# A change to a kernel

A Trainium2 kernel in Tile. Each change is traced through the code before it is run; then its result is given, and at the end why.

## The inputs

From the reference program:

~~~python
D_MODEL = 2048
BATCH = 1
SEQ = 256
DEPTH = 2
DEC_BATCH = 8
DEC_SEQ = 4
PAST_LEN = 2048
PAGE_SIZE = 128
S5_WIDTH = D_MODEL // 2
CONV_WIDTH = D_MODEL - S5_WIDTH
S5_GROUP_CH = 16
S5_GROUPS = S5_WIDTH // S5_GROUP_CH
S5_STATE = 64
IN_COLS = S5_WIDTH + 2 * CONV_WIDTH
CONV_K = 31
D_FF = (11 * D_MODEL) // 4
FFN_K = 3
PE_DIM = 256
LN_EPS = 1e-5
DT_MIN = 1e-3
DT_MAX = 1e-1
ALPHA = (2.0 * DEPTH) ** 0.25
BETA = (8.0 * DEPTH) ** -0.25
kernel_name = "hymba_s5_conformer_convffn_deepnorm_step"
~~~

The reference program's inputs, by name, type and shape:

~~~text
x_prompt: float32 [1, 256, 2048]
x_sample: float32 [8, 4, 2048]
state_s5_re: float32 [2, 8, 64, 64]
state_s5_im: float32 [2, 8, 64, 64]
cache_conv: float32 [2, 8, 30, 1024]
cache_ffn_conv: float32 [2, 8, 2, 11264]
p_prompt: float32 [2, 1, 256, 256]
p_sample: float32 [2, 8, 4, 256]
w_in: float32 [2, 2048, 3072]
s5_lam_re: float32 [2, 64, 64]
s5_lam_im: float32 [2, 64, 64]
s5_log_dt: float32 [2, 64]
s5_b_re: float32 [2, 64, 64, 16]
s5_b_im: float32 [2, 64, 64, 16]
s5_c_re: float32 [2, 64, 16, 64]
s5_c_im: float32 [2, 64, 16, 64]
s5_d: float32 [2, 64, 16]
s5_w_glu: float32 [2, 1024, 1024]
conv_w: float32 [2, 31, 1024]
conv_b: float32 [2, 1024]
conv_ln_g: float32 [2, 1024]
conv_ln_b: float32 [2, 1024]
w_out: float32 [2, 2048, 2048]
ln1_g: float32 [2, 2048]
ln1_b: float32 [2, 2048]
ffn_w_up: float32 [2, 2048, 11264]
ffn_conv_w: float32 [2, 3, 11264]
ffn_conv_b: float32 [2, 11264]
ffn_w_down: float32 [2, 5632, 2048]
ln2_g: float32 [2, 2048]
ln2_b: float32 [2, 2048]
pe_w: float32 [2, 256, 2048]
pe_w_gate: float32 [2, 2048, 2048]
ln3_g: float32 [2, 2048]
ln3_b: float32 [2, 2048]
~~~

## The kernel

This version passes the check below. Parts that the changes do not touch are left out, as marked.

~~~python
from contextlib import ExitStack
import concourse.bass as bass
import concourse.tile as tile
from concourse import mybir
from concourse.masks import make_identity
F32 = mybir.dt.float32
F32R = mybir.dt.float32r
I32 = mybir.dt.int32
AF = mybir.ActivationFunctionType
OP = mybir.AluOpType
P = 128
DM = 2048
KD = DM // P
SEQ = 256
NB = 8
NT = 4
TOK = SEQ + NB * NT
DEPTH = 2
GROUPS = 64
ST = 64
CIN = 16
NPAIR = GROUPS // 2
S5C = 8
CVC = 8
CK = 31
FF = 44
FH = (15, 15, 14)
# ... lines 28 to 32 left out
CBW = CW + NB * CS
STW = CBW - 3
EW = 2 + SEQ + NB * 6
TG = TOK // 3
STEP = 4
NCH = TOK // STEP
UB = 8
SB = 8
SPLIT_AHEAD = 2
RAW_BUFS = 4
SUB_BUFS = 5
LO_BUFS = 4
RATE = (1.05, 0.9)
SETUP_RATE = 3
BANK = 1400.0
TICK = 2
U_LAG = 8000.0
BACK_LAG = 7000.0
LOAD_LAG = 8000.0
PS_LAG = 1500.0
PJ_LAG = 6000.0
Q_LAG = 3000.0
W1 = 8
MEAN = 4
B_LAG = 6000.0
M0_LAG = 8000.0
# ... lines 59 to 64 stand in the diff
NATIVE = 10
G_CUT = (32, 40, 64, 64)
U_AT = {1: [4], 2: [5], 3: [6], 4: [7]}
PRM = {}
_o = 0
for _n, _w in (("ln1_g", 16), ("ln1_b", 16), ("ln2_g", 16), ("ln2_b", 16),
               ("conv_b", 8), ("conv_ln_g", 8), ("conv_ln_b", 8), ("s5_d", 8),
               ("ffn_conv_w0", 88), ("ffn_conv_w1", 88), ("ffn_conv_w2", 88), ("ffn_conv_b", 88)):
    PRM[_n] = _o
    _o += _w
NPRM = _o
NMIX = PRM["ffn_conv_w0"]
EPARTS = ((0, 1), (2, 3, 4, 5), (6, 7), (8, 9), (10, 11, 12, 13), (14, 15))
def _order(mat, ms, ks, g):
    ms, ks = list(ms), list(ks)
    out = [(mat, k, m) for k in ks for m in ms[:g]]
    for m in ms[g:]:
        out += [(mat, k, m) for k in ks]
    return out
def layer_phases():
    ph = [("u0", _order("w_in", range(4), range(KD), 4))]
    for j in range(CVC):
        ph.append((f"p{j}", _order("w_in", [8 + j, 16 + j], range(KD), 0)))
        if j in U_AT:
            ph.append((f"v{j}", _order("w_in", U_AT[j], range(KD), 0)))
    ph.append(("g", _order("s5_w_glu", range(8), range(8), 4)))
    ph.append(("o", _order("w_out", range(KD), range(KD), 5)))
    for z, ms in enumerate(EPARTS[:3]):
        ph.append((f"e{z}", _order("pe_w", ms, range(PEK), 0)))
    j0 = 0
    for h, n in enumerate(FH):
        ms = [m for j in range(j0, j0 + n) for m in (j, FF + j)]
        ph.append((f"up{h}", _order("ffn_w_up", ms, range(KD), 5 if h == 0 else 0)))
# ... lines 98 to 101 left out
        ph.append((f"dn{h}", dn))
        j0 += n
    for z, ms in enumerate(EPARTS[3:]):
        ph.append((f"e{3 + z}", _order("pe_w", ms, range(PEK), 0)))
    ph.append(("pg", _order("pe_w_gate", range(KD), range(KD), 5)))
    return ph
PHASES = layer_phases()
NBLK = sum(len(b) for _, b in PHASES)
NUNIT = NBLK // UB
# ... lines 111 to 130 left out
class Core:
    def __init__(self, tc, a, ctx):
# ... lines 133 to 142 left out
        self.pos = 0
# ... lines 144 to 150 left out
    def stream_dma(self, upto):
        upto = min(upto, self.nblk // UB - 1)
        while self.next_dma <= upto:
            u = self.next_dma
            t = self.wp.tile([P, UB * P], F32, tag="wraw", name="wraw", bufs=RAW_BUFS)
            self.nc.sync.dma_start(t, self.a["wts"][u])
            self.raw[u] = t
            self.next_dma += 1
    def stream_hi(self, upto):
        upto = min(upto, self.nblk // SB - 1)
        while self.next_hi <= upto:
            s = self.next_hi
            if s < NATIVE:
                self.stream_dma(s)
                self.sub[s] = [self.raw.pop(s)]
# ... lines 166 to 169 left out
            hi = self.wp.tile([P, SB * P], F32R, tag="whi", name="whi", bufs=SUB_BUFS)
            self.nc.scalar.activation(hi, self.raw[s], AF.Copy)
            self.sub[s] = [hi]
            self.next_hi += 1
    def stream_lo(self, upto):
        upto = min(upto, self.nblk // SB - 1)
        while self.next_lo <= upto:
# ... lines 177 to 181 left out
            lo = self.wp.tile([P, SB * P], F32R, tag="wlo", name="wlo", bufs=LO_BUFS)
            self.V.tensor_tensor(lo, self.raw.pop(s), self.sub[s][0].bitcast(F32), OP.subtract)
            self.sub[s].append(lo)
            self.next_lo += 1
            self.freed.append((s + RAW_BUFS, self.dve_c + FREE_LAG))
    def next_block(self):
        s, o = divmod(self.pos, SB)
        if o == 0:
# ... lines 190 to 193 left out
            self.sub.pop(s - 1, None)
# ... lines 195 to 198 left out
        self.pos += 1
        return [w[:, o * P:(o + 1) * P] for w in self.sub[s]]
    def start(self, gen, rate):
        b = [gen, rate, 0.0]
        self.bg.append(b)
        return b
    def defer(self, n, fn):
        self.late.append([n, fn])
    def at(self, ns, fn):
        self.timed.append((self.pe_t + ns, fn))
# ... lines 209 to 213 left out
    def flush(self):
        while self.late:
            self.late.pop(0)[1]()
    def tick(self):
        for x in self.late:
            x[0] -= 1
        while self.late and self.late[0][0] <= 0:
            self.late.pop(0)[1]()
        while self.freed and self.freed[0][1] <= self.pe_t:
            self.stream_dma(self.freed.pop(0)[0])
# ... lines 224 to 266 left out
    def pipeline(self, n, stages):
        last = max(d for d, _ in stages)
        for t in range(n + last):
            for d, f in stages:
                if 0 <= t - d < n:
                    f(t - d)
            if t >= last:
                yield
    def lazy(self, gen):
        self.lz, self.lz_n = gen, 0
    def need(self, k):
        while self.lz is not None and self.lz_n <= k + LOOK:
            try:
                next(self.lz)
                self.lz_n += 1
            except StopIteration:
                self.lz = None
    def acc_tile(self):
        while self.evq and self.evq[0][0] <= self.acc_n - 5:
            self.evict()
        self.acc_n += 1
        return self.ps.tile([P, 512], F32, tag="acc", name="acc", bufs=5)
    def evict(self):
        self.evq.pop(0)[1]()
        self.ev_pos = self.pos
    def sums(self, blocks):
        tot = {}
        for _, k, m in blocks:
            tot[m] = tot.get(m, 0) + 1
        return tot, {m: 0 for m in tot}, {}
# ... lines 297 to 306 stand in the diff
            if m not in accs:
                if wide and len(accs) == 4:
                    accs[m] = (1 << 30, self.ps.tile([P, 512], F32, tag="one", name="acc5", bufs=1))
                else:
                    t = self.acc_tile()
                    accs[m] = (self.acc_n, t)
            out = accs[m][1][:, :TOK]
            n = seen[m]
            first, last = n == 0, n == tot[m] - 1
            if len(w) == 1:
                self.pe_t += 485.0
                nc.tensor.matmul(out, w[0], self.x32[k], start=first, stop=last)
            else:
# ... lines 320 to 328 stand in the diff
            seen[m] += 1
            if last:
                a, t = accs.pop(m)
                self.evq.append((a, lambda m=m, t=t: evac(m, t[:, :TOK])))
            if self.evq and self.pos - self.ev_pos >= EV_GAP:
                self.evict()
        while self.evq:
            self.evict()
    def strips(self, out, w, x, start, stop):
        for b in range(4):
            c = slice(32 * b, 32 * b + 32)
            self.nc.tensor.matmul(out[c], w[:, c], x, start=start, stop=stop, tile_position=(0, 32 * b))
    def ln_begin(self, n):
        return {"n": n, "i": 0}
    def ln_tile(self, tag, bufs=1):
        return self.lp.tile([P, TOK], F32, tag=tag, name=tag, bufs=bufs)
    def ln_banks(self, st, n):
        if st["n"] != DM:
            return [self.acc_tile() for _ in range(n)]
        t = self.ps.tile([P, 2, 512], F32, tag="two", name="lnp", bufs=1)
        return [t[:, i] for i in range(n)]
    def ln_acc(self, st, v, last=False):
        nc = self.nc
        i = st["i"]
        st["i"] += 1
        if i == 0:
            def mean():
                cps = self.ln_banks(st, 1)[0]
                nc.tensor.matmul(cps[:, :TOK], self.ones_d, v, start=True, stop=True)
                st["c"], st["s1"], st["s2"] = self.ln_tile("ln_c"), self.ln_tile("ln_s1"), self.ln_tile("ln_s2")
                nc.scalar.activation(st["c"], cps[:, :TOK], AF.Copy, scale=float(DM) / P)
                st["v0"] = v
            def first():
                self.V.tensor_tensor(v, v, st["c"], OP.subtract)
                nc.scalar.activation(st["s2"], v, AF.Square)
            self.defer(st.get("mean", 2) if st["n"] == DM else MEAN, mean)
            self.defer(2, first)
            return
        def shift():
            if not (last and st.get("pre")):
                self.V.tensor_tensor(v, v, st["c"], OP.subtract)
            st["q"] = self.ln_tile("ln_q", 1)
            nc.scalar.activation(st["q"], v, AF.Square)
        def add():
            if last:
                st["tail"] = (v, st["q"])
                return
            self.V.tensor_tensor(st["s1"], st["v0"] if i == 1 else st["s1"], v, OP.add)
            self.V.tensor_tensor(st["s2"], st["s2"], st["q"], OP.add)
        self.defer(1, shift)
        self.defer(2, add)
    def ln_pre(self, st, v, scale=1.0):
        def pre():
# ... lines 382 to 388 stand in the diff
        V = self.V
        full, col = self.ones_d, self.ones_d[:, 0:1]
        mul = float(DM) / st["n"]
        self.flush()
        b0, b1 = self.ln_banks(st, 2)
        tail = st["tail"]
        st["md"], st["r"] = b1[:, :TOK], b0[:, 8:8 + TOK]
        def stats(k, i, v):
            for z in range(3):
                nc.tensor.matmul(b0[:TG, 3 * i + z:3 * i + z + 1], v[:, TG * z:TG * z + TG], col,
                                 start=(k + i + z == 0), stop=(k + i + z == 4))
        stats(0, 0, st["s1"])
        stats(0, 1, st["s2"])
        nc.tensor.matmul(b1[:, :TOK], full, st["s1"], start=True, stop=False)
        fill(0)
        if ahead:
            self.stream_lo(self.pos // SB + SPLIT_AHEAD + 1)
        stats(1, 0, tail[0])
        nc.tensor.matmul(b1[:, :TOK], full, tail[0], start=False, stop=True)
        stats(1, 1, tail[1])
# ... lines 409 to 418 stand in the diff
        V.tensor_scalar(yi, q.bitcast(I32), 1, None, op0=OP.logical_shift_right)
        V.tensor_scalar(yi, yi, -1.0, 1597463007.0, op0=OP.mult, op1=OP.add)
        y = yi.bitcast(F32)
        V.tensor_tensor(t, y, y, OP.mult)
        V.tensor_tensor(t, t, q, OP.mult)
        V.tensor_scalar(w, t, 0.375, -1.25, op0=OP.mult, op1=OP.add)
        V.tensor_tensor(t, t, w, OP.mult)
        V.scalar_tensor_tensor(w, t, 1.875, y, op0=OP.add, op1=OP.mult)
        V.tensor_tensor(t, w, w, OP.mult)
        V.scalar_tensor_tensor(t, t, 0.5, q, op0=OP.mult, op1=OP.mult)
        V.scalar_tensor_tensor(w, t, 1.5, w, op0=OP.subtract, op1=OP.mult)
        y = w
        dg = self.ln_tile("ln_q")[:TG].rearrange("p (z t) -> p z t", z=3)
        V.scalar_tensor_tensor(dg, self.ident[:TG, :TG].rearrange("p (o t) -> p o t", o=1).to_broadcast([TG, 3, TG]),
                               -float(DM), y.rearrange("p (z o) -> p z o", o=1).to_broadcast([TG, 3, TG]),
                               op0=OP.mult, op1=OP.mult)
        for f in subs:
            f()
        fill(1)
        nc.tensor.matmul(b0[:, 8:8 + TOK], self.ones_d[:TG], dg.rearrange("p z t -> p (z t)"),
                         start=True, stop=True)
        if keep:
            t2 = self.ln_tile("ln_s2")
            nc.scalar.activation(t2, st["r"], AF.Copy)
            st["r"] = t2
    def ln_sub(self, st, v):
        nc = self.nc
        self.V.tensor_tensor(v, v, st["md"], OP.subtract)
    def ln_scale(self, st, v):
        t = self.ln_tile("ln_d", 2)
        self.V.tensor_tensor(t, v, st["r"], OP.mult)
        return t
    def split_hi(self, k, src, scale=1.0):
        self.nc.scalar.activation(self.xh[k], src, AF.Copy, scale=scale)
    def split_lo(self, k, src, scale=1.0):
        if scale == 1.0:
            self.V.tensor_tensor(self.xl[k], src, self.xh[k].bitcast(F32), OP.subtract)
        else:
            self.V.scalar_tensor_tensor(self.xl[k], src, scale, self.xh[k].bitcast(F32),
                                                op0=OP.mult, op1=OP.subtract)
    def split_x(self, k, src, scale=1.0):
        self.split_hi(k, src, scale)
        self.split_lo(k, src, scale)
    def xs(self, k):
        self.need(k)
        return self.xh[k], self.xl[k]
    def prm(self, name, i):
        if name in ("ln3_g", "ln3_b"):
# ... lines 467 to 471 left out
    def ln_layer(self, st, which, fill=None):
        nc = self.nc
        early = 3
        self.ln_finish(st, fill, subs=[lambda m=m: self.ln_sub(st, self.x32[m]) for m in range(early)])
        gb = [(self.prm(f"ln{which}_g", m), self.prm(f"ln{which}_b", m)) for m in range(KD)]
        def norm(m):
            t = self.ln_scale(st, self.x32[m])
            g, b = gb[m]
            nc.scalar.activation(self.xh[m], t, AF.Identity, bias=b, scale=g)
            nc.scalar.activation(self.x32[m], t, AF.Identity, bias=b, scale=g)
        def low(m):
            self.V.tensor_tensor(self.xl[m], self.x32[m], self.xh[m].bitcast(F32), OP.subtract)
        norm(0)
        if fill:
            fill(2)
        self.lazy(self.pipeline(KD, ((2, lambda m: m and norm(m)), (3, low),
                                     (0, lambda m: m < early or self.ln_sub(st, self.x32[m])))))
        self.need(-LOOK)
    def setup(self, mp):
# ... lines 491 to 493 left out
        room = [(self.stack_tile(mp).rearrange("p s w -> p (s w)"), 4 * STW // C)]
        room += [(self.sm[n].rearrange("p q i m -> p (q i m)"), k) for n, k in (("e", 16), ("o", 13))]
        used = [0]
        def tl(w=C):
            k = -(-w // C)
            while used[0] + k > room[0][1]:
                room.pop(0)
# ... lines 501 to 519 left out
        w = [tl() for _ in range(5)]
# ... lines 521 to 527 left out
        thl, t1, t2, f = tl(), tl(), tl(), tl()
        thr = mp.tile([P, C], F32R, tag="yw", name="thr", bufs=1)
# ... lines 530 to 532 left out
        V.tensor_scalar(t1, thh, C1, None, op0=OP.mult)
        V.tensor_scalar(t2, t1, MG, -MG, op0=OP.add, op1=OP.add)
        V.tensor_tensor(t1, t1, t2, OP.subtract)
# ... lines 536 to 538 left out
        V.tensor_tensor(f, t1, t2, OP.add)
# ... lines 540 to 542 left out
        V.tensor_scalar(t1, f, 4294967296.0, None, op0=OP.mult)
        V.tensor_copy(self.fint, t1)
        sn, sh, cm, cs = tl(), tl(), tl(), tl()
        yield None
        nc.scalar.activation(sn, f, AF.Sin, scale=6.283185307179586)
        nc.scalar.activation(sh, f, AF.Sin, scale=3.141592653589793)
# ... lines 549 to 557 left out
        V.tensor_tensor(t1, li, li, OP.mult)
        V.tensor_tensor(den, den, t1, OP.add)
# ... lines 560 to 572 left out
        V.tensor_tensor(t1, a1i, li, OP.mult)
        V.tensor_tensor(qr, qr, t1, OP.add)
        V.tensor_tensor(qr, qr, den, OP.mult)
        V.tensor_tensor(qi, a1i, lr, OP.mult)
        V.tensor_tensor(t1, nr, li, OP.mult)
        V.tensor_tensor(qi, qi, t1, OP.subtract)
# ... lines 579 to 582 left out
        u1 = [tl(3 * C).rearrange("p (k c) -> p k c", k=3) for _ in range(2)]
        qs = [tl(4 * C).rearrange("p (k c) -> p k c", k=4) for _ in range(2)]
        def cmul(o, x, y, n):
            w = [u[:, :n] for u in u1]
            y = [v.rearrange("p (k c) -> p k c", k=1).to_broadcast([P, n, C]) for v in y]
# ... lines 588 to 599 left out
        for _ in range(W1):
            yield None
        tp = self.ps.tile([P, 512], F32, tag="one", name="tp", bufs=1)
# ... lines 603 to 616 left out
    def wait(self, ns):
        t = self.pe_t + ns
        for _ in range(40):
# ... lines 620 to 626 left out
    def stack_tile(self, mp, j=0):
        if j % 2:
            return self.big_tile().bitcast(F32).rearrange("p (s w) -> p s w", s=4)
        return mp.tile([P, 4, STW], F32, tag="stack", name="stack", bufs=1)
# ... lines 631 to 648 left out
    def s5_into(self, m, bt, qb):
        V = self.V
        shp = [P, 4, 2, ST]
        V.tensor_tensor(m, qb, bt[:, :, 0:1].to_broadcast(shp), OP.mult)
        V.tensor_tensor(qb, qb, bt[:, :, 1:2].to_broadcast(shp), OP.mult)
# ... lines 654 to 657 left out
    def s5_out(self, l, c, cc, bc, pw, bs, work):
        nc, V = self.nc, self.V
        sl = slice(l * NPAIR + 4 * c, l * NPAIR + 4 * c + 4)
        shp = [P, 4, 4, 2 * CIN]
        m1, m2 = work(shp), work(shp)
        cb = cc.rearrange("p q i o -> p q (i o)").rearrange("p q (k w) -> p q k w", k=1).to_broadcast(shp)
        ap = [self.aP[:, i, :, sl].rearrange("p k q -> p q k").rearrange("p q (k o) -> p q k o", o=1)
              .to_broadcast(shp) for i in range(2)]
# ... lines 666 to 671 left out
        nc.scalar.activation(pw[:, :, 0, 0], cc[:, :, 0], AF.Copy)
        nc.scalar.activation(pw[:, :, 1, 0], cc[:, :, 1], AF.Copy, scale=-1.0)
        yield 1.0
        shp = [P, 4, 2 * CIN]
        s1, s2 = work(shp), work(shp)
        bb = bc.rearrange("p q i o -> p q (i o)")
        qq = [self.q[:, i, sl].rearrange("p (q o) -> p q o", o=1).to_broadcast(shp) for i in range(2)]
# ... lines 679 to 685 left out
    def s5_steps(self, bs, pw, kp):
        nc = self.nc
        kps = self.ps.tile([P, 512], F32, tag="one", name="kps", bufs=1)
# ... lines 689 to 695 left out
        for g in range(2):
            nc.scalar.activation(kp[:, 3:7, g], kv, AF.Copy, scale=self.mask2[:, g:g + 1])
    def s5_early(self, l, pool):
        nc, V, eng = self.nc, self.V, self.nc.sync
        def once(n, shp):
            return pool.tile(shp, F32, name=n, tag=n, bufs=1)
# ... lines 702 to 707 left out
        def work(shp):
            n = 1
            for d in shp[1:]:
                n *= d
            t = pool.tile([P, 512], F32, tag="sw", name="sw", bufs=3)[:, :n]
            if len(shp) == 3:
                return t.rearrange("p (a b) -> p a b", b=shp[2])
            return t.rearrange("p (a b c) -> p a b c", b=shp[2], c=shp[3])
        for c in range(S5C):
# ... lines 717 to 722 left out
            ed, od, kd = [self.dp.tile(shp, F32, tag=f"{n}_d{c}", name=f"{n}_d{c}", bufs=1) for n, shp in (
# ... lines 724 to 732 left out
            k0 = kp[:, 3].rearrange("p g o -> p (g o)")
            V.scalar_tensor_tensor(k0, self.eye, sd[:, c:c + 1], k0, op0=OP.mult, op1=OP.add)
# ... lines 735 to 738 left out
    def s5(self, l, mp):
# ... lines 740 to 742 left out
        def once(n, shp):
            return mp.tile(shp, F32, name=n, tag=n, bufs=1)
# ... lines 745 to 760 left out
        def work(shp):
            while finals:
                finals.pop(0)()
            n = 1
            for d in shp[1:]:
                n *= d
            t = mp.tile([P, 2 * N4], F32, tag="sw", name="sw", bufs=4)[:, :n]
            if len(shp) == 3:
                return t.rearrange("p (a b) -> p a b", b=shp[2])
            return t.rearrange("p (a b c) -> p a b c", b=shp[2], c=shp[3])
        def initial():
            hw = mp.tile([P, NPAIR, NB], F32, name="hw", tag="yw")
            shp = [P, NPAIR, NB]
            sl = slice(l * NPAIR, (l + 1) * NPAIR)
            ar, ai = [self.aP[:, i, 3, sl].rearrange("p (c o) -> p c o", o=1).to_broadcast(shp) for i in range(2)]
# ... lines 776 to 782 left out
        def load_e(c, eng, bt=None):
            if early:
                e = mp.tile([P, 4, 2, ST], F32, name="sbt", tag="sbt", bufs=1)
                eng.dma_start(e, early[c][0])
                return (e,)
            bt = bt or self.s5_load(l, c, mp, eng, "b")
            return bt, self.s5_load(l, c, mp, eng, "q")
# ... lines 790 to 794 left out
        def load_o(c, eng):
            if early:
                o = mp.tile([P, 4, 2, 4, CIN], F32, name="sqb", tag="sqb", bufs=1)
# ... lines 798 to 800 left out
            return self.s5_load(l, c, mp, eng, "o")
        def load_u(c):
            us = mp.tile([P, 4, NCH], F32, name="ust", tag="ust", bufs=2)
# ... lines 804 to 807 left out
        def make_e(c, bt, qb=None):
# ... lines 809 to 814 left out
            for g in range(2):
                nc.scalar.activation(ef[:, :, g * ST:(g + 1) * ST], mf, AF.Copy, scale=self.mask2[:, g:g + 1])
        def make_o(c, cc, bc=None):
            if early:
                pk = cc
            else:
# ... lines 821 to 828 left out
                k0 = kp[:, 3].rearrange("p g o -> p (g o)")
                V.scalar_tensor_tensor(k0, self.eye, self.prm("s5_d", c), k0, op0=OP.mult, op1=OP.add)
# ... lines 831 to 837 left out
            for g in range(2):
                h = slice(g * ST, (g + 1) * ST)
                nc.scalar.activation(of[h, :, :, g], pf[h], AF.Copy)
# ... lines 841 to 847 left out
        def tables(c):
            tb = mp.tile([P, 2, N4], I32, tag="stb", name="stb", bufs=1)
            shp = [P, 4, NCH]
            f = self.fint[:, cols(c)].rearrange("p (q o) -> p q o", o=1).to_broadcast(shp)
            n = self.tix.rearrange("p (o n) -> p o n", o=1).to_broadcast(shp)
            tv = tb.rearrange("p k (q n) -> p k q n", n=NCH)
            G.tensor_tensor(tv[:, 1], n, f, OP.mult)
            G.tensor_tensor(tb[:, 0], tb[:, 1], self.quart.to_broadcast([P, N4]), OP.add)
            m = self.mag[:, cols(c)].rearrange("p (q o) -> p q o", o=1).to_broadcast(shp)
            k = self.keep.rearrange("p (o n) -> p o n", o=1).to_broadcast(shp)
# ... lines 858 to 860 left out
            self.at(2500.0, lambda: nc.scalar.activation(f, tb, AF.Sin, scale=6.283185307179586 / 4294967296.0))
            return f
        def inject(us):
            v = self.ps.tile([P, 2, 512], F32, tag="two", name="bu", bufs=1)
# ... lines 865 to 869 left out
        def scan(c, v, tb):
            shp = [P, 2, N4]
            cosb, sinb = [tb[:, k:k + 1].to_broadcast(shp) for k in range(2)]
            A, B = work(shp), work(shp)
# ... lines 874 to 901 left out
            finals.append(final)
        def project(c, us):
            y = self.ps.tile([P, 512], F32, tag="one", name="y", bufs=1)
# ... lines 905 to 911 left out
        def gelu(c, y):
            y5 = mp.tile([P, N4], F32, tag="y5", name="y5", bufs=1)
            w = mp.tile([P, N4], F32, tag="yw", name="yw", bufs=1)
            nc.scalar.activation(w, y[:, :N4], AF.Square)
            nc.scalar.activation(y5, y[:, :N4], AF.Copy)
            self.at(PS_LAG + 1000.0, lambda: state.update(y=False))
            nc.scalar.activation(w, w, AF.Identity, bias=1.0, scale=0.044715)
            yield from self.wait(1500.0)
            V.tensor_tensor(w, w, y5, OP.mult)
            nc.scalar.activation(w, w, AF.Tanh, scale=0.7978845608028654)
# ... lines 922 to 927 left out
            def back():
                for q in range(4):
                    nc.sync.dma_start(u[32 * q:32 * q + 32], dv[:, :, q])
                self.gdone.append((c, self.pe_t + LOAD_LAG))
# ... lines 932 to 936 left out
        def prep():
# ... lines 938 to 944 left out
            for c in range(S5C):
# ... lines 946 to 949 left out
                if c + 1 < S5C:
                    self.at(B_LAG, lambda: nxt.append(load_e(c + 1, nc.sync)))
                yield from make_o(c, *go)
                if c + 1 < S5C:
# ... lines 954 to 956 left out
                    ge = nxt.pop()
                    yield from self.wait(3000.0)
            self.rate = RATE[l]
        def main():
# ... lines 961 to 965 left out
            for c in range(S5C):
# ... lines 967 to 975 left out
                streams.insert(0, tail(c, us.pop(c)))
# ... lines 977 to 983 left out
        def tail(c, us):
            yield from self.wait(PJ_LAG)
            while finals:
                finals.pop(0)()
# ... lines 988 to 996 left out
        bt0 = None if early else self.s5_load(l, 0, mp, nc.gpsimd, "b")
        if l:
            G.tensor_copy(kp[:, 0, 0, 0:1], self.x32[0][:, 0:1])
        G.memset(bs, 0.0)
        G.memset(kp[:, 0:3], 0.0)
        G.memset(H[:, :, :, 0:1], 0.0)
        if l == 0:
            self.rate = SETUP_RATE
            yield from self.setup(mp)
        us, ready = {}, set()
        streams = [loads(), prep(), main()]
        yield from self.among(streams)
        nc.gpsimd.dma_start(a["fin"][l], fin)
    def mixer(self, l, ph):
        nc, a = self.nc, self.a
        V = self.V
        with self.tc.tile_pool(name="mx", bufs=1) as mp:
            self.u32 = [mp.tile([P, TOK], F32, name=f"u32_{c}", tag=f"u32_{c}") for c in range(S5C)]
            cvo = [mp.tile([P, TOK], F32, name=f"cvo_{c}", tag=f"cvo_{c}") for c in range(CVC)]
            self.u_d, self.gdone = {}, []
            scan = self.scan = self.start(self.s5(l, mp), 0.0)
            def ev_u(m, acc):
                t = self.u32[m].rearrange("p (s n) -> p s n", s=STEP)
                nc.scalar.activation(t, acc.rearrange("p (n s) -> p s n", s=STEP), AF.Copy)
                d = self.dp.tile([P, STEP, NCH], F32, tag=f"u_d{m}", name=f"u_d{m}", bufs=1)
                nc.gpsimd.dma_start(d, t)
# ... lines 1023 to 1032 stand in the diff
                def back(eng):
                    for s in range(4):
                        eng.dma_start(out[32 * s:32 * s + 32], d[:, s:s + STW].rearrange("(b c) w -> c b w", b=4))
                back(nc.gpsimd if j < CVC - 1 else nc.sync)
                nc.gpsimd.dma_start(a["convo"][l, j], d)
                stacks[j] = out
            def window(t, b, off):
                w = t[:, b, off:off + (NB - 1) * CS + NT]
                return bass.AP(tensor=w.tensor, offset=w.offset, ap=[list(w.ap[0]), [CS, NB], [1, NT]])
            gsplit = set()
            def split_g(force=False, n=S5C):
                while n and self.gdone and (force or self.gdone[0][1] <= self.pe_t):
                    c = self.gdone.pop(0)[0]
                    self.split_x(8 + c, self.u32[c])
                    gsplit.add(c)
                    n -= 1
            def conv(j):
                st, cw = stacks.pop(j), cws.pop(j)
                o = self.acc_tile()
                for k in range(8):
                    self.tick()
                    self.pe_t += 500.0
                    if j == CVC - 3 and k >= 4:
                        split_g(n=1)
                    for b in range(4):
                        nc.tensor.matmul(o[32 * b:32 * b + 32, :SEQ], cw[:, b, k], st[:, b, 4 * k:4 * k + SEQ],
                                         start=(k == 0), stop=False, tile_position=(0, 32 * b))
                    for b in range(4):
                        nc.tensor.matmul(o[32 * b:32 * b + 32, SEQ:TOK], cw[:, b, k], window(st, b, CW + 4 * k),
# ... lines 1062 to 1067 stand in the diff
                d = self.dp.tile([P, CBW], F32, tag="cb_d", name="cb_d", bufs=2)
                cbuf[j] = (cb, d)
                part = {}
                def ev(m, acc):
                    t = mp.tile([P, TOK], F32, tag="cvt", name="cvt", bufs=3)
                    if m < 16:
                        nc.scalar.activation(t, acc, AF.Copy, scale=0.5)
                        part["v"] = t
                        return
                    nc.scalar.activation(t, acc, AF.Tanh, scale=0.5)
                    v = part["v"]
                    def glu():
                        V.scalar_tensor_tensor(cb[:, 30:30 + SEQ], t[:, :SEQ], 1.0, v[:, :SEQ],
                                               op0=OP.add, op1=OP.mult)
                        new = cb[:, CW:].rearrange("p (b t) -> p b t", t=CS)[:, :, CK - 1:CK - 1 + NT]
                        V.scalar_tensor_tensor(new, t[:, SEQ:].rearrange("p (b t) -> p b t", t=NT), 1.0,
                                               v[:, SEQ:].rearrange("p (b t) -> p b t", t=NT),
                                               op0=OP.add, op1=OP.mult)
                        nc.gpsimd.dma_start(d, cb)
                        part["done"] = True
                    self.defer(2, glu)
                self.run(ph[f"p{j}"], self.xs, ev)
                if j > 1:
                    conv(j - 2)
                if j:
                    taps(j - 1)
                while "done" not in part:
                    self.late.pop(0)[1]()
# ... lines 1096 to 1098 left out
            def xs_g(k):
# ... lines 1100 to 1104 left out
                return self.xh[8 + k], self.xl[8 + k]
            def ev_g(m, acc):
                t = mp.tile([P, TOK], F32, tag="cvt", name="gt", bufs=3)
                nc.scalar.activation(t, acc, AF.Tanh, scale=0.25)
                w = mp.tile([P, TOK], F32, tag="cvt", name="gt", bufs=3)
# ... lines 1110 to 1115 left out
            conv(CVC - 2)
            taps(CVC - 1)
            self.run(ph["g"][G_CUT[0] - 12:G_CUT[0]], xs_g, ev_g, sums)
            self.finish(scan)
            conv(CVC - 1)
            def fill(z):
                self.run(ph["g"][G_CUT[z]:G_CUT[z + 1]], xs_g, ev_g, sums)
            fill(0)
            self.flush()
            self.ln_finish(cst, lambda z: z and fill(z), keep=True)
            th = {}
            def c_norm(j):
                t = self.ln_scale(cst, cvo[j])
                nc.scalar.activation(cvo[j], t, AF.Identity, bias=self.prm("conv_ln_b", j),
                                     scale=self.prm("conv_ln_g", j))
                nc.scalar.activation(t, cvo[j], AF.Tanh, scale=0.5)
                th[j] = t
            def c_silu(j):
                V.scalar_tensor_tensor(cvo[j], th.pop(j), 1.0, cvo[j], op0=OP.add, op1=OP.mult)
                self.split_hi(8 + j, cvo[j], 0.5)
            self.lazy(self.pipeline(CVC, ((0, lambda j: self.ln_sub(cst, cvo[j])), (1, c_norm), (2, c_silu),
                                          (3, lambda j: self.split_lo(8 + j, cvo[j], 0.5)))))
            if G_CUT[2] < G_CUT[3]:
                fill(2)
            self.load_p(l, mp)
            st = self.ln_begin(DM)
            def xs_o(k):
                self.need(min(k - 3, 7) - LOOK)
                return self.xh[k], self.xl[k]
# ... lines 1145 to 1152 left out
    def load_p(self, l, mp):
# ... lines 1154 to 1157 left out
        p32 = mp.tile([P, PEK, TOK], F32, name="p32", tag="sw", bufs=4)
        nc.sync.dma_start(p32, self.a["pt"][l])
        nc.scalar.activation(self.phi, p32, AF.Copy)
        self.V.tensor_tensor(self.plo, p32, self.phi.bitcast(F32), OP.subtract)
    def embed_part(self, ph, z, e):
        self.run(ph[f"e{z}"], lambda k: (self.phi[:, k], self.plo[:, k]),
                 lambda m, acc: self.nc.scalar.activation(e[m % 8], acc, AF.Copy, scale=0.5))
    def ffn(self, l, ph, st, e8):
        nc, a = self.nc, self.a
        V = self.V
        with self.tc.tile_pool(name="ff", bufs=1) as fp:
# ... lines 1169 to 1181 left out
            def ev_up(m, acc):
# ... lines 1183 to 1188 left out
                nc.scalar.activation(e[:, 2:2 + SEQ], acc[:, :SEQ], AF.Copy)
                nc.scalar.activation(es[:, :, 2:6], acc[:, SEQ:].rearrange("p (b t) -> p b t", t=NT), AF.Copy)
                o = fp.tile([P, EW], F32, tag="fo", name="fo", bufs=3)
                w = EW - 2
                nc.scalar.activation(o[:, :w], e[:, 2:EW], AF.Identity,
                                     bias=self.prm("ffn_conv_b", m), scale=self.prm("ffn_conv_w2", m))
# ... lines 1195 to 1203 left out
                g = half.pop(j)
                th = fp.tile([P, EW], F32, tag="fth", name="fth", bufs=3)
                nc.scalar.activation(th[:, :w], g[:, :w], AF.Tanh, scale=0.5)
# ... lines 1207 to 1212 left out
                nc.scalar.activation(hh[i], h, AF.Copy, scale=0.5)
# ... lines 1214 to 1218 left out
            def ev_dn(m, acc):
                V.tensor_tensor(self.x32[m], self.x32[m], acc, OP.add)
                if last:
# ... lines 1222 to 1225 left out
            for h, n in enumerate(FH):
                last = h == len(FH) - 1
# ... lines 1228 to 1235 left out
                if last and l + 1 < DEPTH:
# ... lines 1237 to 1242 left out
    def embed(self, l, ph, st, e8):
        nc, a = self.nc, self.a
        V = self.V
        with self.tc.tile_pool(name="pg", bufs=1) as ep:
            e = e8 + [ep.tile([P, TOK], F32, name=f"e{m}", tag=f"e{m}") for m in range(8, KD)]
            self.ln_layer(st, 2, lambda z: self.embed_part(ph, 3 + z, e[8:]))
            st3 = self.ln_begin(DM)
            st3["mean"] = 4
            def ev(m, acc):
                t = ep.tile([P, TOK], F32, tag="et", name="et", bufs=2)
                nc.scalar.activation(t, acc, AF.Tanh, scale=0.5)
                V.scalar_tensor_tensor(t, t, 1.0, e[m], op0=OP.add, op1=OP.mult)
                V.scalar_tensor_tensor(self.x32[m], self.x32[m], 1.0 if m == KD - 1 else ALPHA, t,
                                       op0=OP.mult, op1=OP.add)
                self.ln_acc(st3, self.x32[m], m == KD - 1)
                if m == 6:
                    self.ln_pre(st3, self.x32[KD - 1], ALPHA)
            self.run(ph["pg"], self.xs, ev, wide=True)
        if l + 1 < DEPTH:
            self.ln_layer(st3, 3)
            return
        own = (0, 1, 2, 7, 10, 13)
        led = [m for m in range(KD) if m not in own]
        shifted, x = {}, self.x32
        def shift(m):
            t = self.acc_tile()[:, :TOK]
            nc.tensor.matmul(t, self.ident, x[m], start=True, stop=False)
            nc.tensor.matmul(t, self.ident, st3["nm"], start=False, stop=True)
# ... lines 1271 to 1282 stand in the diff
            if m in own:
                if m > own[2]:
                    self.ln_sub(st3, x[m])
                V.tensor_tensor(x[m], x[m], r if m > own[2] else st3["r"], OP.mult)
            else:
                V.tensor_tensor(x[m], shifted.pop(m), r, OP.mult)
            while rest and len(shifted) < 5:
                shift(rest.pop(0))
            g, b = self.prm("ln3_g", m), self.prm("ln3_b", m)
            if m in (5, 9, 12):
# ... lines 1293 to 1299 stand in the diff
        self.pp = ctx.enter_context(tc.tile_pool(name="pp", bufs=1))
        self.wp = ctx.enter_context(tc.tile_pool(name="wp", bufs=1))
        self.lp = ctx.enter_context(tc.tile_pool(name="lp", bufs=1))
        self.ps = ctx.enter_context(tc.tile_pool(name="ps", bufs=1, space=bass.MemoryType.PSUM))
        self.dp = ctx.enter_context(tc.tile_pool(name="dp", bufs=1, space=bass.MemoryType.DRAM))
        pp = self.pp
        self.x32 = [pp.tile([P, TOK], F32, name=f"x32_{k}") for k in range(KD)]
        self.xh = [pp.tile([P, TOK], F32R, name=f"xh_{k}") for k in range(KD)]
        self.xl = [pp.tile([P, TOK], F32R, name=f"xl_{k}") for k in range(KD)]
        self.ones_d = pp.tile([P, P], F32, name="ones_d")
        self.ident = pp.tile([P, P], F32, name="ident")
        self.quart = pp.tile([P, 1], I32, name="quart")
        self.tix = pp.tile([P, NCH], I32, name="tix")
        self.keep = pp.tile([P, NCH], F32, name="keep")
        self.eye = pp.tile([P, 32], F32, name="eye")
        for k in range(KD):
            nc.sync.dma_start(self.x32[k], a["xt"][k])
            if k % 2 and k < 2 * RAW_BUFS:
                self.stream_dma(k // 2)
        nc.vector.memset(self.ones_d, 1.0 / DM)
        warm = self.lp.tile([P, 1], F32, tag="warm", name="warm", bufs=1)
        nc.scalar.activation(warm, self.ones_d[:, 0:1], AF.Silu)
        make_identity(nc, self.ident)
        nc.gpsimd.memset(self.quart, 1 << 30)
        e = SEQ // STEP
        nc.gpsimd.iota(self.tix[:, :e], pattern=[[STEP, e]], base=0, channel_multiplier=0)
        nc.gpsimd.memset(self.tix[:, e:], 0)
        nc.gpsimd.memset(self.keep, 0.0)
        nc.gpsimd.memset(self.keep[:, 1:e], 1.0)
        nc.gpsimd.tensor_tensor(self.eye, self.ident[:, 0:32], self.ident[:, 32:64], OP.add)
        for k in (64, 96):
            nc.gpsimd.tensor_tensor(self.eye, self.eye, self.ident[:, k:k + 32], OP.add)
# ... lines 1332 to 1344 left out
        for l in range(DEPTH):
# ... lines 1346 to 1349 left out
            with tc.tile_pool(name="e8", bufs=1) as ep:
# ... lines 1351 to 1353 left out
        assert self.pos == self.nblk
# ... lines 1355 to 1357 left out
def _pack(inp):
    import numpy as np
    f = {k: np.asarray(v, dtype=np.float32) for k, v in inp.items()}
    o = {}
    wts = np.empty((DEPTH, NUNIT, P, UB, P), np.float32)
    seq = [b for _, bl in PHASES for b in bl]
    for mat in sorted({b[0] for b in seq}):
        idx = np.array([i for i, b in enumerate(seq) if b[0] == mat])
        ks = np.array([seq[i][1] for i in idx])
        ms = np.array([seq[i][2] for i in idx])
        for l in range(DEPTH):
            w = f[mat][l]
            w = w.reshape(w.shape[0] // P, P, w.shape[1] // P, P).transpose(0, 2, 1, 3)
            wts[l, idx // UB, :, idx % UB, :] = w[ks, ms]
    o["wts"] = wts.reshape(DEPTH * NUNIT, P, UB * P)
    def feat(xp, xs):
        x = np.concatenate([xp.reshape(SEQ, -1), xs.reshape(NB * NT, -1)], 0)
        return np.ascontiguousarray(x.T)
    o["xt"] = feat(f["x_prompt"], f["x_sample"]).reshape(KD, P, TOK)
    o["pt"] = np.stack([feat(f["p_prompt"][l], f["p_sample"][l]).reshape(PEK, P, TOK).transpose(1, 0, 2)
                        for l in range(DEPTH)])
    prm = np.zeros((DEPTH, P, NPRM), np.float32)
    for l in range(DEPTH):
        def put(name, v):
            v = v.reshape(-1, P).T
            prm[l, :, PRM[name]:PRM[name] + v.shape[1]] = v
        for n in ("ln1_g", "ln1_b", "ln2_g", "ln2_b", "conv_b", "conv_ln_g", "conv_ln_b",
                  "ffn_conv_b", "s5_d"):
            put(n, f[n][l])
        for t in range(3):
            put(f"ffn_conv_w{t}", f["ffn_conv_w"][l, t])
    o["prm"] = prm
    o["ln3"] = np.stack([f[n].reshape(DEPTH, KD, P) for n in ("ln3_g", "ln3_b")], 1).transpose(3, 0, 1, 2)
    def st(v):
        return v.reshape(DEPTH, NPAIR, 2, ST).transpose(2, 3, 0, 1).reshape(P, DEPTH * NPAIR)
    ld = np.broadcast_to(f["s5_log_dt"][..., None], (DEPTH, GROUPS, ST))
    o["s5par"] = np.stack([st(f["s5_lam_re"]), st(f["s5_lam_im"]), st(ld)], 1)
    b = np.stack([f[n].reshape(DEPTH, S5C, 4, 2, ST, CIN) for n in ("s5_b_re", "s5_b_im")], 4)
    b = b.transpose(0, 1, 3, 6, 2, 4, 5).reshape(DEPTH, S5C, 1, 32, 4, 2, ST)
    o["s5b"] = np.broadcast_to(b, (DEPTH, S5C, 4, 32, 4, 2, ST)).reshape(DEPTH, S5C, P, 4, 2, ST)
    def by_state(names, order):
        v = np.stack([f[n].transpose(order).reshape(DEPTH, NPAIR, 2, ST, CIN) for n in names], 2)
        return v.transpose(0, 3, 4, 1, 2, 5).reshape(DEPTH, P, NPAIR, 2, CIN)
    o["s5bs"] = by_state(("s5_b_re", "s5_b_im"), (0, 1, 2, 3))
# ... lines 1402 to 1414 stand in the diff
        cv[..., CW + b * CS:CW + b * CS + CK - 1] = cc[:, :, :, b]
    o["convi"] = cv
    o["ffni"] = f["cache_ffn_conv"].reshape(DEPTH, NB, 2, 2, FF, P).transpose(0, 5, 4, 3, 1, 2)
    m2 = np.zeros((P, 2), np.float32)
    for g in range(8):
        m2[g * CIN:(g + 1) * CIN, g % 2] = 1.0
    o["mask2"] = m2
    return {k: np.ascontiguousarray(v) for k, v in o.items()}
OUTS = {
    "y": (KD, P, TOK),
    "fin": (DEPTH, P, NPAIR, 2, 9),
    "convo": (DEPTH, CVC, P, CBW),
    "ffno": (DEPTH, P, FF, 2, 9, 2),
}
def _unpack(r):
    import numpy as np
    y = r["y"].reshape(DM, TOK)
    yp = np.ascontiguousarray(y[:, :SEQ].T).reshape(1, SEQ, DM)
    ys = np.ascontiguousarray(y[:, SEQ:].T).reshape(NB, NT, DM)
    fin = r["fin"].reshape(DEPTH, 2, ST, NPAIR, 2, 9).transpose(4, 0, 5, 3, 1, 2)
    fin = np.ascontiguousarray(fin).reshape(2, DEPTH, 9, GROUPS, ST)
    co = r["convo"]
    cp = np.ascontiguousarray(co[..., SEQ:SEQ + CK - 1].transpose(0, 3, 1, 2)).reshape(DEPTH, 1, CK - 1, CVC * P)
    cs = co[..., CW:].reshape(DEPTH, CVC, P, NB, CS)[..., NT:NT + CK - 1]
    cs = np.ascontiguousarray(cs.transpose(0, 3, 4, 1, 2)).reshape(DEPTH, NB, CK - 1, CVC * P)
    ff = np.ascontiguousarray(r["ffno"].transpose(0, 4, 5, 3, 2, 1)).reshape(DEPTH, 9, 2, 2 * FF * P)
# ... lines 1441 to 1457 left out
~~~

## The check

Each version is built for the chip and then run in the instruction-level simulator with its race detector on. The run must end, and the outputs must be finite and agree with the reference within bounds. A version can fail by a data race, a semaphore race, a deadlock, NaN or inf, wrong values, a read of memory that it has not written, or a refusal by the build. The simulator fills memory that was never written with NaN and refuses most reads of bytes that still belong to an earlier tile. Tile gives a tile its slot at its first write; tiles of one tag take their slots in the order in which the code first writes them, while other ready work may be reordered; a deadlock over slots is found when the kernel is built.

## Change 1, to the kernel above

~~~diff
--- before.py
+++ after.py
@@ -59,6 +59,7 @@
 L0_LAG = 4000.0
 LOOK = 1
 FREE_LAG = 500.0
+LATE_LOW = 2
 EARLY_LAG = 7000.0
 EARLY_RATE = 0.5
 EV_GAP = 10
@@ -297,10 +298,12 @@
     def run(self, blocks, xs, evac, sums=None, wide=False):
         nc = self.nc
         tot, seen, accs = sums or self.sums(blocks)
-        k0, pend = blocks[0][1], []
+        lead, pend = [], []
         for _, k, m in blocks:
-            if pend and k != k0:
-                for out, w, xl in pend:
+            if k not in lead and len(lead) < LATE_LOW:
+                lead.append(k)
+            if pend and (k not in lead or seen[m] == tot[m] - 1 or self.pos // SB > pend[0][0] + 1):
+                for _, out, w, xl in pend:
                     nc.tensor.matmul(out, w, xl, start=False, stop=False)
                 pend = []
             w = self.next_block()
@@ -320,9 +323,9 @@
                 xh, xl = xs(k)
                 self.pe_t += 400.0
                 nc.tensor.matmul(out, w[0], xh, start=first, stop=False)
-                if k == k0 and not last and (pend or not seen[m]):
+                if k in lead and not last and (pend or not seen[m]):
                     nc.tensor.matmul(out, w[1], xh, start=False, stop=False)
-                    pend.append((out, w[0], xl))
+                    pend.append(((self.pos - 1) // SB, out, w[0], xl))
                 else:
                     nc.tensor.matmul(out, w[0], xl, start=False, stop=False)
                     nc.tensor.matmul(out, w[1], xh, start=False, stop=last)
@@ -382,7 +385,7 @@
             st["pre"] = True
             self.V.scalar_tensor_tensor(v, v, scale, st["c"], op0=OP.mult, op1=OP.subtract)
         self.defer(3, pre)
-    def ln_finish(self, st, fill=None, keep=False, subs=()):
+    def ln_finish(self, st, fill=None, keep=False, subs=(), neg=False):
         nc = self.nc
         ahead = fill and st["n"] == DM
         fill = fill or (lambda i: None)
@@ -409,10 +412,12 @@
         q, t, w = [self.lp.tile([TG, 3], F32, tag=f"ln_n{k}", name=f"ln_n{k}", bufs=1) for k in range(3)]
         e = self.lp.tile([TG, 6], F32, tag="ln_ne", name="ln_ne", bufs=1)
         yi = self.lp.tile([TG, 3], I32, tag="ln_ni", name="ln_ni", bufs=1)
-        if keep:
-            t1 = self.ln_tile("ln_s1")
-            nc.scalar.activation(t1, st["md"], AF.Copy, scale=mul)
-            st["md"] = t1
+        t1 = self.ln_tile("ln_s1")
+        nc.scalar.activation(t1, st["md"], AF.Copy, scale=mul)
+        if neg:
+            st["nm"] = self.ln_tile("ln_c")
+            nc.scalar.activation(st["nm"], st["md"], AF.Copy, scale=-1.0)
+        st["md"] = t1
         V.tensor_scalar(e, b0[:TG, 0:6], mul, None, op0=OP.mult)
         V.tensor_tensor(q, e[:, 0:3], e[:, 0:3], OP.mult)
         V.scalar_tensor_tensor(q, e[:, 3:6], EPS, q, op0=OP.add, op1=OP.subtract)
@@ -1023,10 +1028,18 @@
                 self.u_d[m] = (d, self.pe_t + U_LAG)
             self.run(ph["u0"], self.xs, ev_u)
             cst = self.ln_begin(CVC * P)
-            stacks, cbuf, cws = {}, {}, {}
+            stacks, cbuf, cws, wts = {}, {}, {}, {}
+            def load_w(j):
+                wts[j] = mp.tile([P, 32], F32, tag="cwt", name="cwt", bufs=2)
+                nc.sync.dma_start(wts[j], a["convt"][l, j])
             def taps(j):
+                if j + 1 < CVC:
+                    load_w(j + 1)
                 cws[j] = mp.tile([P, 4, 8, 32], F32, tag="cw", name="cw", bufs=1)
-                nc.gpsimd.dma_start(cws[j], a["convw"][l, j])
+                shp = [P, 32, 32]
+                nc.gpsimd.tensor_tensor(cws[j].rearrange("p b k o -> p (b k) o"),
+                                        wts.pop(j).rearrange("p (w o) -> p w o", o=1).to_broadcast(shp),
+                                        self.eye.rearrange("p (w o) -> p w o", w=1).to_broadcast(shp), OP.mult)
             def stack(j):
                 cb, d = cbuf.pop(j)
                 out = self.stack_tile(mp, j)
@@ -1062,6 +1075,7 @@
                                          start=False, stop=(k == 7), tile_position=(0, 32 * b))
                 nc.scalar.activation(cvo[j], o[:, :TOK], AF.Identity, bias=self.prm("conv_b", j))
                 self.ln_acc(cst, cvo[j], j == CVC - 1)
+            load_w(0)
             for j in range(CVC):
                 cb = mp.tile([P, CBW], F32, tag="cbuf", name="cbuf", bufs=1)
                 nc.gpsimd.dma_start(cb, a["convi"][l, j])
@@ -1271,12 +1285,10 @@
             shifted[m] = t
         def fill(z):
             if z == 1:
-                st3["nm"] = self.ln_tile("ln_c")
-                nc.scalar.activation(st3["nm"], st3["md"], AF.Copy, scale=-1.0)
                 for m in led[:3]:
                     shift(m)
-        self.ln_finish(st3, fill, subs=[lambda m=m: self.ln_sub(st3, x[m]) for m in own[:3]])
-        r = self.ln_tile("ln_s1")
+        self.ln_finish(st3, fill, subs=[lambda m=m: self.ln_sub(st3, x[m]) for m in own[:3]], neg=True)
+        r = self.ln_tile("ln_s2")
         nc.scalar.activation(r, st3["r"], AF.Copy)
         rest = led[3:]
         for m in range(KD):
@@ -1293,7 +1305,7 @@
                 V.tensor_scalar(x[m], x[m], g, b, op0=OP.mult, op1=OP.add)
             else:
                 nc.scalar.activation(x[m], x[m], AF.Identity, bias=b, scale=g)
-            (nc.gpsimd if m % 2 else nc.sync).dma_start(a["y"][m], x[m])
+            nc.sync.dma_start(a["y"][m], x[m])
     def build(self):
         nc, tc, a = self.nc, self.tc, self.a
         ctx = self.ctx
@@ -1402,13 +1414,10 @@
     o["s5c"] = by_state(("s5_c_re", "s5_c_im"), (0, 1, 3, 2))
     o["h0"] = np.stack([f[n].reshape(DEPTH, NB, NPAIR, 2, ST).transpose(0, 3, 4, 2, 1).reshape(DEPTH, P, NPAIR, NB)
                         for n in ("state_s5_re", "state_s5_im")], 3)
-    cw = np.zeros((DEPTH, CVC, 4, 32, 4, 8, 32), np.float32)
     w = np.zeros((DEPTH, 32, CVC * P), np.float32)
     w[:, :CK] = f["conv_w"]
     w = w.reshape(DEPTH, 8, 4, CVC, 4, 32).transpose(0, 3, 2, 5, 4, 1)
-    for i in range(32):
-        cw[:, :, :, i, :, :, i] = w[:, :, :, i]
-    o["convw"] = cw.reshape(DEPTH, CVC, P, 4, 8, 32)
+    o["convt"] = w.reshape(DEPTH, CVC, P, 32)
     cv = np.zeros((DEPTH, CVC, P, CBW), np.float32)
     cc = f["cache_conv"].reshape(DEPTH, NB, CK - 1, CVC, P).transpose(0, 3, 4, 1, 2)
     for b in range(NB):
~~~

### Trace

1. Hunks in order.
- `LATE_LOW = 2`: new module constant.
- `run`: `k0` becomes a list `lead` of up to two k values. `pend` entries gain a sub index, and the flush has three conditions. Touches `whi` lifetimes and PSUM accumulators.
- `ln_finish`: `t1` (tag `ln_s1`) is now always written. With `neg`, a tile of tag `ln_c` takes the negated mean.
- `mixer`: `load_w`, tag `cwt`, bufs 2, DMA from `a["convt"]`. `taps` builds `cw` with a GpSimd multiply in place of a DMA.
- `load_w(0)` before the loop over j.
- `embed`: `nm` comes from `ln_finish`; `r` moves to `ln_s2`.
- The `y` output DMAs all go on sync.
- `_pack`: `convw` is replaced by `convt`, [DEPTH, 8, 128, 32].

2. Can a pended low product be lost? The flush runs on `k not in lead or seen[m] == tot[m] - 1 or ...`. Take `e0`, m=0, two k blocks. k=0 has seen 0, so it is pended. At k=1, `lead` is [0, 1] and seen is 1 = tot-1, so the flush comes first; that block is `last` and runs its own `stop=last` matmul. Complete.

For `p0` after the native blocks: m=16, k=0 and k=1 pended, k=2 flushes, k=15 stops. The next m starts again, since `not seen[m]` is true. For `up0` with five accumulators, k=0 and k=1 give ten entries and the first k=2 block flushes. All of these land before each accumulator's stop.

3. Can a run end with `pend` filled? A whole phase ends on some m's last block, which flushes. The sliced phase is `g`. Its [20:32] part has k 5, 6, 7 with seen[m]=5, so `pend or not seen[m]` is false and nothing is pended. [32:40] is m=4 with k 0..7, flushed at k=2. [40:64] repeats that for m 5..7. The earlier slice stands in left-out lines; if it is [0:20], it covers k 0..4 and flushes at k=2. The order inside `dn` is left out too, but the last-block rule does not depend on that order.

4. Accumulation flags: the first matmul is `w[0], xh, start=first`, and everything later has start=False. Each accumulator owns a bank from `acc_tile` or `acc5`, so no other start clears its written-bits while it is open. The PSUM page says a matmul without the first flag adds where the bit is set, so moving a low product later alters only the rounding order.

5. Does a delayed read of `w[0]` outlive its `whi` slot? The entry records `(self.pos - 1) // SB`, read after `next_block` has incremented pos, so it is the block's own sub s. The flush fires once `self.pos // SB > s + 1`, before `next_block` enters s+2. Worst start: pos = 8s+7. Entries continue through 8s+15, and at pos 8s+16 the test is s+2 > s+1, so the flush happens. While in sub s+1, splitting 2 or 3 ahead reaches s+3 or s+4; five slots hold s..s+4. The streaming calls inside `next_block` are left out, but s+5 would have to be streamed from s+1 to conflict. `stream_lo` in `ln_finish` runs outside any `run`, with `pend` empty. `w[1]` is consumed at once, so `wlo` lives no longer than before. After an early flush, seen is nonzero and `pend` is empty, so the direct branch is taken.

6. Is `xl` overwritten before its delayed read? `xs(k)` calls `need(k)`, which traces `low` before the entry is appended. A later rewrite of the same `xl[k]` belongs to a later LN, to `split_g` or `ev_g` once the `w_in` phases have returned, or to `split_lo(8 + j, ...)` in the lazy generator set after `ln_finish`, when the `g` slices have returned. Nothing inside the two-k window rewrites it.

7. `t1 = self.ln_tile("ln_s1")`, one buffer: its old holder `st["s1"]` is read by `stats(0, 0, ...)` and the `b1` matmul, both written earlier in code. The copy reads `st["md"]`, the PSUM view of `b1`, after its `stop=True` matmul. For n = 2048, mul is 1.0, so the mean keeps its value. For `cst` the behaviour is the old `keep` path.

Who claims `ln_s1` next? The following LN writes `s1` at i=1. In `pg` the first evacuation follows k=15 of the first group, when `need(15)` has driven all 16 steps, so every `ln_sub` reading `md` is already traced. `u0` before `cst` and `up0` before the ffn LN behave likewise. No reader is stranded behind a one-slot tag.

8. `neg`: the `ln_c` tile is filled from `st["md"]`, which is still PSUM because `st["md"] = t1` comes after. The old `c` was last read by the shifts and `pre`, emptied by `self.flush()` at the top. `fill(1)` then calls `shift`, which reads `st3["nm"]`; it is written earlier in the same function. The sign is -1.0 with mul 1, as before.

9. `r` in `ln_s2`: the old `s2` has its last read in `stats(0, 1, st["s2"])`, and `keep` is false so `t2` does not exist. Had `r` stayed on `ln_s1`, it would contest `md`, which m = 7, 10, 13 still read; the new tag avoids that.

10. Conv tables by numbers. The old host table held w[l,j,q,i,b,k] at partition 32q+i, column (b, k, i). The new `convt` has partition 32q+i and column 8b+k. The device writes cw[p, 8b+k, o] = wt[p, 8b+k] * eye[p, o], and `eye` is the sum of four 32-column slices of the identity, so it is 1 exactly where o = p mod 32. Equal, with exact zeros. Both inputs and the output are SBUF fp32 [128, 32, 32]; no PSUM operand, so GpSimd may run it. `eye` is written in `build` before any layer.

11. `cwt` trips: `load_w(0)`; taps(0) loads 1 and pops 0; taps(1) loads 2 into slot 0 once taps(0)'s multiply has read it; taps(7) skips the load and pops 7. `cw` has one slot: `conv(j - 2)` is written before `taps(j - 1)`, and `conv(CVC - 2)` before `taps(CVC - 1)`. Each wait points to earlier code, so no cycle forms between the sync load, the multiply and the conv matmuls. The multiply is a tracked GpSimd write, so the matmuls wait on it as they did on the DMA.

12. Space grows by two 128-byte rows in `mx`; the total cannot be formed. The declaration of inputs is left out; `_pack` writes `convt` and the only printed reader uses that name. The `y` DMAs read `x[m]` after its last write, and the queue alone changes.

13. Weighing: no printed line gives a certain fault. The riskiest new access is the deferred read of `w[0]` across a sub boundary, closed by `self.pos // SB > pend[0][0] + 1` against five `whi` slots. What remains is unprinted streaming distance and SBUF room. The forecast is a pass.

Verdict before the run: it passes the check (chance of passing: 84 in 100).

### Result

The version passed the check.

## Why change 1 passed

A near version deadlocked:

~~~text
DeadlockException: Deadlock detected!
Tile acc5_5514 (needed by I-5515, InstMatmult from kernel.py::325) is waiting for a slot of tag 'one' of pool 'ps' (bufs=1); all of that tag's slots are held by lnm_5364.
Tile wraw_5619 (needed by I-5620, InstDMACopy from kernel.py::157) is waiting for a slot of tag 'wraw' (without tag= or offset=, a tile's tag is its name) of pool 'wp' (bufs=4); all of that tag's slots are held by wraw_5428, wraw_5446, wraw_5533, wraw_5583.
[cut]
~~~

From that version to this one (the hunks that bear on the fault; 3 others are left out):

~~~diff
--- before.py
+++ after.py
@@ -349,8 +349,6 @@
         if st["n"] != DM:
             return [self.acc_tile() for _ in range(n)]
-        t = [self.ps.tile([P, 2, 512], F32, tag="two", name="lnp", bufs=1)[:, 0]]
-        if n > 1:
-            t.append(self.ps.tile([P, 512], F32, tag="one", name="lnm", bufs=1))
-        return t
+        t = self.ps.tile([P, 2, 512], F32, tag="two", name="lnp", bufs=1)
+        return [t[:, i] for i in range(n)]
     def ln_acc(self, st, v, last=False):
         nc = self.nc
@@ -415,8 +413,10 @@
         e = self.lp.tile([TG, 6], F32, tag="ln_ne", name="ln_ne", bufs=1)
         yi = self.lp.tile([TG, 3], I32, tag="ln_ni", name="ln_ni", bufs=1)
-        if keep:
-            t1 = self.ln_tile("ln_s1")
-            nc.scalar.activation(t1, st["md"], AF.Copy, scale=mul)
-            st["md"] = t1
+        t1 = self.ln_tile("ln_s1")
+        nc.scalar.activation(t1, st["md"], AF.Copy, scale=mul)
+        if neg:
+            st["nm"] = self.ln_tile("ln_c")
+            nc.scalar.activation(st["nm"], st["md"], AF.Copy, scale=-1.0)
+        st["md"] = t1
         V.tensor_scalar(e, b0[:TG, 0:6], mul, None, op0=OP.mult)
         V.tensor_tensor(q, e[:, 0:3], e[:, 0:3], OP.mult)
~~~

The easiest place to break is the mean's PSUM bank against the fifth accumulator of a wide run. The near version put the mean in tag `one` (`name="lnm", bufs=1`) and, without `keep`, left `st["md"]` as a view of it. After the first few, which `subs` and `need(-LOOK)` trace, the lazy pipeline traces its `ln_sub` reads only as the following `run` calls `need(k)`. That run's fifth accumulator, `acc5`, takes the same single slot during its first k.

The message names this pair: acc5_5514 waits for tag `one`, held by lnm_5364. The wraw_5619 wait fits a backed-up weight stream: the remaining mean reads likely stand on Vector behind weight splits that need later matmuls. The cut text leaves that link unshown.

Here `return [t[:, i] for i in range(n)]` keeps both banks in tag `two`, which `acc5` never requests. `nc.scalar.activation(t1, st["md"], AF.Copy, scale=mul)` followed by `st["md"] = t1` also moves the late mean reads to SBUF. The kernel before the change already had the `two` allocation; that protected its PSUM mean. The rule, from the language of slots and the message: a one-slot tag must not be requested before later-traced reads of its holder when those reads can depend on the requester. Whether the copy to SBUF alone suffices was not run.

On a chip. No chip run of this version is shown, and a pass in the simulator leaves that open.

The trace in hindsight. The forecast was right. Steps 7 and 9 carried most of it: they follow the mean into `ln_s1` and show why `r` could not stay on `ln_s1` while m = 7, 10, 13 still read `md`. Neither compares the LN's PSUM tags with `acc5`, the conflict the near run shows.
Step 5 gives no ground for "After an early flush, seen is nonzero": an accumulator not yet met would have seen[m] = 0 and be pended again. The printed phases with a ten-entry window (`o`, `up0`, `pg`) start at multiples of 8 blocks, so that window does not trigger that flush.
Step 3's [0:20] slice, step 5's streaming distance and step 12's input declaration and space rested on left-out lines; the pass settles them for this build.

To carry over. When an LN change moves a PSUM result or keeps it as a view for lazily traced reads, check which later accumulator asks for the same one-slot tag before the last of those reads is written.
